# A change to a kernel

A Trainium2 kernel in raw Bass. Each change is traced through the code before it is run; then its result is given, and at the end why.

## The inputs

From the reference program:

~~~python
D_MODEL = 1024
BATCH = 1
SEQ = 256
DEPTH = 2
N_MIXERS = 3
D_PLE = 256
NORM_EPS = 1e-6
Q_BLOCK = 128
NEG_INF = -1e30
MLA_HEADS = 16
MLA_Q_RANK = 384
MLA_KV_RANK = 256
MLA_NOPE = 64
MLA_ROPE = 32
MLA_V = 64
ROPE_THETA = 10000.0
DIL_PATTERNS = ((128, 1), (512, 4), (2048, 16))
DIL_GROUPS = len(DIL_PATTERNS)
DIL_HEADS = 16
DIL_HEAD_DIM = 64
REL_BUCKETS = 32
REL_MAX_DIST = 2048
FOX_HEADS = 16
FOX_HEAD_DIM = 64
D_FF = -(-8 * D_MODEL // (3 * 256)) * 256
GRID_W = 64
CTX_LEN = 256
EPS = 1e-6
NEG_INF_2 = -1e30
DA_HEADS = 4
DA_HEAD_DIM = 64
DA_QK_WIDTH = DA_HEADS * 2 * DA_HEAD_DIM
DA_V_WIDTH = DA_HEADS * 2 * DA_HEAD_DIM
ROPE_AXIS = DA_HEAD_DIM // 2
ROPE_HALF = ROPE_AXIS // 2
SG_CHUNK = 128
SG_GROUPS = 4
SG_WIDTH = 512
SG_GROUP_DIM = SG_WIDTH // SG_GROUPS
NA_HEADS = 8
NA_HEAD_DIM = 64
NA_WIDTH = NA_HEADS * NA_HEAD_DIM
NA_ROWS_MAX = 8
NA_COLS = 16
N_BRANCH = 3
BRANCH_WIDTH = 512
OFF_KA = 0
OFF_VA = OFF_KA + DA_QK_WIDTH
OFF_KC = OFF_VA + DA_V_WIDTH
def setup_inputs(seed=0):
    out = dict(first_inputs(seed))
    for name, value in second_inputs(seed + 1).items():
        if name != "x":
            out[name + "_2"] = value
    return out
def setup_inputs(seed=0):
    import zlib
    import numpy as np
    out = dict(_drawn_inputs(seed))
    spreads = {}
    factors = {'b_ada_2': 4.078,
     'g_norm_mix_2': 8.0,
     'g_norm_ffn_2': 8.0,
     'da_lambda_2': 8.0,
     'da_subln_g_2': 8.0,
     'sg_ln_g_2': 8.0,
     'sg_ln_b_2': 8.0,
     'sg_b_2': 8.0,
     'na_rpb_2': 8.0,
     'moe_b_group_2': 8.0,
     'moe_b_router_2': 8.0,
     'g_final_2': 2.823}
    for name, (base, spread) in spreads.items():
        noise = np.random.default_rng([zlib.crc32(name.encode()), seed]).standard_normal(out[name].shape)
        drawn = base * np.exp(spread * noise) if base else spread * noise
        out[name] = jnp.asarray(drawn.astype(out[name].dtype))
    for name, factor in factors.items():
        out[name] = (out[name] * factor).astype(out[name].dtype)
    return out
~~~

## The kernel

This version passes the check below. Parts that the changes do not touch are left out, as marked.

~~~python
import math
from contextlib import ExitStack
import numpy as np
import concourse.bass as bass
from concourse import mybir
F32 = mybir.dt.float32
F32R = mybir.dt.float32r
I32 = mybir.dt.int32
U32 = mybir.dt.uint32
ALU = mybir.AluOpType
ACT = mybir.ActivationFunctionType
X = mybir.AxisListType.X
P = 128
D = 1024
KD = D // P
# ... lines 16 to 18 left out
DEPTH = 2
# ... lines 20 to 96 left out
    def next(self, sem, by=1):
# ... lines 98 to 101 left out
class Gemm:
    def __init__(self, w, k_tiles, chunks, tiles, split=False):
        self.w, self.k_tiles, self.chunks, self.tiles, self.split = w, k_tiles, chunks, tiles, split
        self.groups = [(k, min(KG, k_tiles - k)) for k in range(0, k_tiles, KG)]
        self.first, self.first_split, self.ends = [], [], []
def columns(c0, c1, width=BANK):
    return [(c, min(width, c1 - c)) for c in range(c0, c1, width)]
def build_program(nc, I, out):
    ctx = ExitStack()
    with ctx:
# ... lines 112 to 117 left out
        def sem(name):
            return ctx.enter_context(nc.semaphore(name))
# ... lines 120 to 140 left out
        pair = [ctx.enter_context(nc.psum_tensor(f"banks{2 * i}", [P, 2 * BANK], F32)) for i in range(4)]
# ... lines 142 to 164 left out
        def xT(kt, t, tiles=MAX_TILES):
# ... lines 166 to 175 left out
        def slot(c, kn, width, memory=None):
# ... lines 177 to 195 left out
        high_ready, low_ready = sem("weights_high_ready"), sem("weights_low_ready")
# ... lines 197 to 205 left out
        dve_step, act_step, pool_step = sem("vector_step"), sem("scalar_step"), sem("pool_step")
        s_ready, max_ready, p_ready = sem("scores_ready"), sem("max_ready"), sem("probs_ready")
        exp_ready = sem("exp_ready")
        pT_ready, pTs_ready = sem("probsT_ready"), sem("probsT_copied")
        o_ready, o_used = sem("attn_out_ready"), sem("attn_out_used")
        bias_in = [sem("bias_in_0"), sem("bias_in_1")]
        dil_scores, dil_max, dil_exp = sem("dil_scores_ready"), sem("dil_biased_max_ready"), sem("dil_exp_ready")
        dil_turned = {side_: sem("dil_turned_" + side_) for side_ in ("left", "right")}
        dil_copied = {side_: sem("dil_copied_" + side_) for side_ in ("left", "right")}
        dil_out, dil_out_used = sem("dil_out_ready"), sem("dil_out_used")
        na_bias_in = [sem(f"na_bias_in_{i}") for i in range(4)]
        na_bias_ready = sem("na_bias_masked")
        na_scores, na_max, na_exp = sem("na_scores_ready"), sem("na_max_ready"), sem("na_exp_ready")
        na_turned = [sem("na_turned_0"), sem("na_turned_1")]
        na_copied = [sem("na_copied_0"), sem("na_copied_1")]
        na_out, na_out_used = sem("na_out_ready"), sem("na_out_used")
        inverse_ready, inverse_turned, inverse_copied = (sem("inverse_" + n) for n in ("ready", "turned", "copied"))
        rows_split = sem("rows_split")
        spread_ready = sem("expert_slots_marked")
        ys_out = [sem("expert_y_out_0"), sem("expert_y_out_1")]
        xt_ready, xg_ready = sem("expert_xT_ready"), sem("expert_xT_copied")
        gu_ready, esig_ready, hd_ready = sem("expert_gate_up"), sem("expert_sigmoid"), sem("expert_hidden")
        hT_ready, hTs_ready = sem("expert_hiddenT"), sem("expert_hiddenT_copied")
        d_ready, y_ready = sem("expert_down"), sem("expert_y_copied")
        route_ready = sem("route_ready")
        zero_out = sem("zero_out")
        zeros_made, x_in = sem("zeros_made"), [sem(f"x_in_{t}") for t in range(LT)]
        gather_in = [sem(f"gather_in_{t}") for t in range(MAX_TILES)]
        weighed, x_turned = sem("first_expert_weighed"), sem("x_scaled_and_shifted")
        gated, halves_ready, summed, y_half = (sem("expert_" + n) for n in ("gated", "halves", "summed", "y_half"))
        ov = [{n: sem(f"over{i}_{n}") for n in ("marked", "vector_step", "w_in", "xT", "xT_copied", "gate_up", "halves", "summed",
                                               "sigmoid", "y_half", "hidden", "hiddenT", "hiddenT_copied", "down", "y_copied", "y_out")}
              for i in range(DEPTH)]
        final_ready = sem("final_ready")
        result_out = sem("result_out")
        scratch_out = sem("scratch_out")
        gates_in, ada_bias_in = sem("gates_in"), sem("ada_bias_in")
        low_saved, low_back = sem("x_low_saved"), sem("x_low_back")
# ... lines 244 to 249 stand in the diff
        g_ukv = Gemm(I["mla_w_ukv"][0], MLA_KVR // P, columns(0, MLA_H * (NOPE + MLA_V)), LT)
        g_mla_o = Gemm(I["mla_w_o"][0], KD, columns(0, D), LT, split=True)
        g_ff_in = [Gemm(I["ffn_w_in"][i], KD, columns(0, 2 * D_FF),
                        LT, split=True) for i in range(DEPTH)]
        g_ff_out = [Gemm(I["ffn_w_out"][i], D_FF // P, columns(0, D), LT, split=True) for i in range(DEPTH)]
        g_ple_g = [Gemm(I["ple_w_gate"][i], KD, columns(0, D), LT, split=True) for i in range(DEPTH)]
        g_ple_p = [Gemm(I["ple_w_proj"][i], D_PLE // P, columns(0, D), LT) for i in range(DEPTH)]
        g_dil = Gemm(I["dil_w_qkv"][0], KD, columns(0, DIL_G * 3 * D), LT, split=True)
        g_dil_o = Gemm(I["dil_w_o"][0], KD, columns(0, D), LT, split=True)
        ctx_tiles = [CT, 0]
        all_tiles = [LT + CT, LT]
        g_kv = [Gemm(I["w_in_2"][i], KD, columns(0, OFF_QA), MAX_TILES, split=True) for i in range(DEPTH)]
        g_qz = [Gemm(I["w_in_2"][i], KD, [columns(OFF_QA, OFF_GATE)[n] for n in (3, 2, 0, 1)], all_tiles[i], split=True)
                for i in range(DEPTH)]
        g_gate = [[Gemm(I["w_in_2"][i], KD, columns(OFF_GATE + b * D + n * BANK, OFF_GATE + b * D + (n + 1) * BANK),
                        all_tiles[i], split=True) for n in range(2) for b in range(3)] for i in range(DEPTH)]
        g_branch = [[Gemm(I["w_branch_2"][i, b], BANK // P, columns(n * BANK, (n + 1) * BANK), all_tiles[i],
                          split=True) for n in range(2) for b in range(3)] for i in range(DEPTH)]
        g_out = [Gemm(I["w_out_2"][i], KD, columns(0, D), all_tiles[i], split=True) for i in range(DEPTH)]
        left, right, low_a, low_b, mid_a = (A, 5632), (A, 15360), (A, 2048), (A, 9728), (A, 11776)
        x_lo, x_hi, y_hi, h_hi, first_a = (XT, 0), (XT, 2048), (Y, 2048), (H, 2048), (A, 0)
        behind_attention = [(left, right), (first_a, low_a), (low_b, mid_a), (y_hi, h_hi)]
        behind_ff = [(x_lo, x_hi), (left, right), (y_hi, h_hi), (low_a, low_b)]
        gaps = {
            "mla_o": (behind_attention, (7680, 17408, 17920, 4096)),
            "mid0": ([(left, right)], (17408,)),
            "ff0": (behind_ff, (17920, 14336, 14848, 4096)),
            "dil": ([(left, right), (low_a, low_b), (x_lo, x_hi), (mid_a, h_hi)], (4608, 5120, 7680, 13824)),
            "dil_o": (behind_attention, (7680, 17408, 17920, 4096)),
            "mid1": ([(left, right)], (17920,)),
            "ff1": (behind_ff, (7680, 14336, 14848, 4096)),
            "entry": ([(left, right), (low_a, low_b)], (13824, 4608)),
        }
        pieces = [(i, n) for i in range(DEPTH) for n in range(ADA_N)]
        ada, ada_place, ada_out, ada_turns, ada_number = {}, [], [], [], []
        ada_fills = Tally()
        for name, (places, outs) in gaps.items():
            ada[name] = list(range(len(ada_place), len(ada_place) + len(places)))
# ... lines 288 to 304 left out
        def chunks_of(g):
            return [(g, n) for n in range(len(g.chunks))]
        first_low_by_dve = [g_mla_o, g_dil, g_dil_o] + g_ff_in + g_ple_g + g_out
# ... lines 308 to 328 left out
        for i in range(DEPTH):
# ... lines 330 to 332 left out
            STREAM += chunks_of(g_out[i]) + [("experts", i)]
# ... lines 334 to 340 left out
        chunks, marks, split_ends = 0, Tally(), []
        last_high = []
        high_place, high_free = [], []
        in_upper = set()
        for g, n in STREAM:
            if g == "experts":
# ... lines 347 to 352 left out
                chunks += 6 * NE
# ... lines 354 to 361 left out
            g.first.append(chunks)
            g.first_split.append(len(split_ends))
# ... lines 364 to 367 left out
            chunks += len(g.groups)
# ... lines 369 to 371 left out
            if g.split:
                for end in g.ends[n]:
# ... lines 374 to 376 left out
                    high_free.append(split_ends[before[-1]] if before else None)
# ... lines 378 to 422 left out
        def logits_place(layer):
            return acc_place(g_out[layer].ends[1][-1][1] - all_tiles[layer] + 1)
# ... lines 425 to 514 left out
        def place(units, first):
            n = held(units)
            for u, unit in enumerate(units):
                unit.scores = ps[u % 4] if n == 4 else pair[u % 2]
                a = (2048 if first else 0) + u % n * (2048 // n)
                unit.probs = Y[:, a:a + 2048 // n]
                unit.pT = XT[:, u % 2 * 768:u % 2 * 768 + 768] if first else Y[:, 2048 + u % 2 * 768:2816 + u % 2 * 768]
# ... lines 522 to 529 left out
        def _(sp):
# ... lines 531 to 533 left out
            def take_slot(c):
# ... lines 535 to 539 left out
                elif slots[c] in (8, 9):
                    sp.wait_ge(*last_high[layer_now[0]][slots[c] - 8])
                elif slots[c] in (12, 13):
                    sp.wait_ge(route_x, route_steps(layer_now[0] + 1) - 2)
                elif slots[c] >= 10:
                    sp.wait_ge(route_x, route_steps(layer_now[0] + 1))
            def stream(g, n):
                col, width = g.chunks[n]
# ... lines 548 to 559 left out
            def fetch(which):
                for p in which:
# ... lines 562 to 567 left out
                    elif name == "dil_o":
                        sp.wait_ge(dil_out, 4 * N_PAIRS)
                    elif name in ("mid0", "mid1"):
                        sp.wait_ge(acc_ready, ada_number[ada[opening][0]])
                    elif name in ("ff0", "ff1"):
                        sp.wait_ge(acc_ready, (end_of(g_ff_in[i]), ada_number[ada[f"mid{i}"][0]], ada_number[ada[opening][3]],
                                               end_of(g_ff_out[i]))[n])
                    elif name == "dil":
# ... lines 576 to 599 left out
            def experts(layer):
# ... lines 601 to 611 left out
                for kind, e in order:
# ... lines 613 to 615 left out
                    elif kind == "gu":
# ... lines 617 to 647 left out
            for g, n in STREAM:
                if g == "experts":
                    experts(n)
                elif g == "fetch":
                    fetch(n)
                elif g == "context":
# ... lines 654 to 656 left out
                elif g == "ada":
# ... lines 658 to 665 left out
        def _(pe):
# ... lines 667 to 680 left out
                    pe.wait_ge(acc_used, before)
                return acc_place(n)
            def tr_bank():
                n = made.next(tr_ready) - 1
                if n >= 4:
                    pe.wait_ge(tr_used, n - 3)
                return ps[4 + n % 4]
            def copied():
                pe.wait_ge(tr_used, made.now(tr_ready))
            def group(g, lhs, banks, c, s, k0, kn, width, order):
                pe.wait_ge(high_ready, s + 1)
                wh, wl = high(s, kn, width), slot(c, kn, width, ring_r)
                for t in order:
                    if k0 == 0:
                        banks[t] = acc_bank()
                    for k in range(kn):
                        xh, xl = lhs(k0 + k, t)
                        nc.tensor.matmul(banks[t][:, 0:width], xh, wh[:, k, :], start=k0 + k == 0, stop=False)
                        nc.tensor.matmul(banks[t][:, 0:width], xl, wh[:, k, :], start=False, stop=False)
                pe.wait_ge(low_ready, s + 1)
                for t in order:
                    for k in range(kn):
                        last = nc.tensor.matmul(banks[t][:, 0:width], lhs(k0 + k, t)[0], wl[:, k, :],
                                                start=False, stop=k0 + k == g.k_tiles - 1)
                    if k0 + kn == g.k_tiles:
                        last.then_inc(acc_ready, 1)
                if k0 + kn < g.k_tiles:
                    last.then_inc(w_used, 1)
            def first_chunk(g, lhs, turned, inside=None):
                width = g.chunks[0][1]
                split = g.first_split[0]
                inside_bank = acc_bank() if inside is not None else None
                order = tile_order(g, 0)
                banks = {t: acc_bank() for t in order}
                for t in dict.fromkeys(t for t, _ in turned):
                    for i, (k0, kn) in enumerate(g.groups):
                        pe.wait_ge(high_ready, split + i + 1)
                        pe.wait_ge(tr_used, turned[t, k0 // 4])
                        wh = high(split + i, kn, width)
# ... lines 720 to 726 stand in the diff
                    pe.wait_ge(low_ready, split + i + 1)
                    wl = slot(chunk[0], kn, width, ring_r)
                    chunk[0] += 1
                    for t in order:
                        for k in range(kn):
                            last = nc.tensor.matmul(banks[t][:, 0:width], lhs(k0 + k, t)[0], wl[:, k, :],
                                                    start=False, stop=k0 + k == g.k_tiles - 1)
                        if k0 + kn == g.k_tiles:
                            last.then_inc(acc_ready, 1)
                    if k0 + kn < g.k_tiles:
                        last.then_inc(w_used, 1)
            def gate_ahead(g, lhs, layer, between):
                width = g.chunks[0][1]
                split = g.first_split[0]
                banks = [acc_bank() for _ in range(g.tiles)]
                for i, (k0, kn) in enumerate(g.groups):
                    pe.wait_ge(high_ready, split + i + 1)
                    pe.wait_ge(low_ready, split + i + 1)
                    wh, wl = high(split + i, kn, width), slot(chunk[0] + i, kn, width, ring_r)
                    for t in range(g.tiles):
                        for k in range(kn):
                            xh = lhs(k0 + k, t)[0]
                            nc.tensor.matmul(banks[t][:, 0:width], xh, wh[:, k, :], start=k0 + k == 0, stop=False)
                            nc.tensor.matmul(banks[t][:, 0:width], xh, wl[:, k, :], start=False, stop=False)
                between()
                pe.wait_ge(low_back, 16 * (layer + 1))
                for i, (k0, kn) in enumerate(g.groups):
                    wh = high(split + i, kn, width)
                    for t in range(g.tiles):
                        for k in range(kn):
                            last = nc.tensor.matmul(banks[t][:, 0:width], lhs(k0 + k, t)[1], wh[:, k, :],
                                                    start=False, stop=k0 + k == g.k_tiles - 1)
                        if k0 + kn == g.k_tiles:
                            last.then_inc(acc_ready, 1)
                    if k0 + kn < g.k_tiles:
                        last.then_inc(w_used, 1)
                chunk[0] += len(g.groups)
            def last_chunk(g, lhs, inside, behind):
                n = len(g.chunks) - 1
                width, split = g.chunks[n][1], g.first_split[n]
                lows = [slot(chunk[0] + i, kn, width, ring_r) for i, (_, kn) in enumerate(g.groups)]
                chunk[0] += len(g.groups)
                for t in range(g.tiles):
                    bank = acc_bank()
                    for i, (k0, kn) in enumerate(g.groups):
                        if t == 0:
                            pe.wait_ge(high_ready, split + i + 1)
                        wh = high(split + i, kn, width)
                        for k in range(kn):
                            xh, xl = lhs(k0 + k, t)
                            nc.tensor.matmul(bank[:, 0:width], xh, wh[:, k, :], start=k0 + k == 0, stop=False)
                            nc.tensor.matmul(bank[:, 0:width], xl, wh[:, k, :], start=False, stop=False)
                    inside(t)
                    for i, (k0, kn) in enumerate(g.groups):
                        if t == 0:
                            pe.wait_ge(low_ready, split + i + 1)
# ... lines 783 to 787 left out
                        elif t == g.tiles - 1:
                            last.then_inc(w_used, 1)
                    behind(t)
            def product_chunk(g, n, lhs, turned=None, inside=None):
# ... lines 792 to 794 left out
                col, width = g.chunks[n]
                banks = {}
                for i, (k0, kn) in enumerate(g.groups):
                    if g.split:
                        group(g, lhs, banks, chunk[0], g.first_split[n] + i, k0, kn, width, tile_order(g, n))
# ... lines 800 to 803 left out
                    for t in range(g.tiles):
                        if k0 == 0:
                            banks[t] = acc_bank()
                        for k in range(kn):
                            last = nc.tensor.matmul(banks[t][:, 0:width], lhs(k0 + k, t), w[:, k, :],
# ... lines 809 to 813 left out
            def product(g, lhs, after=None, turned=None, inside=None):
# ... lines 815 to 821 left out
                for n in range(len(g.chunks)):
# ... lines 823 to 826 left out
                behind(len(g.chunks) - 1)
# ... lines 828 to 872 left out
            def attention(units):
# ... lines 874 to 916 left out
                for u in range(len(units)):
                    if u + ahead < len(units):
                        scores(u + ahead)
                    first = wide(units) or units[u].kind == "diff"
                    if u >= 1 and first:
                        values(u - 1)
                    turn_probs(u)
                    if u >= 1 and not first:
# ... lines 925 to 1193 left out
            for i in range(DEPTH):
# ... lines 1195 to 1235 left out
                product_chunk(g_out[i], 0, x_late, turned)
# ... lines 1237 to 1243 left out
                def logits(t):
                    pe.wait_ge(route_x, seen.next(route_x, 2))
                    dst = logits_place(i)[:, t * 36:(t + 1) * 36]
                    if t == 0:
                        pe.wait_ge(acc_used, g_out[i].ends[1][-1][1] - tiles + 1)
# ... lines 1249 to 1265 left out
                last_chunk(g_out[i], x_late, turn_before, logits_before)
                logits(tiles - 2)
                turn_out(tiles - 1)
                turn_back(tiles - 2)
                logits(tiles - 1)
                turn_back(tiles - 1)
                seen.next(route_x, 2)
                pe.wait_ge(src_ready, seen.next(src_ready))
                bank = tr_bank()
                def ranks(a, b):
                    return bank[:, a * NE:b * NE].rearrange("p (t e) -> p t e", e=NE)
                nc.tensor.matmul(bank[:, 0:NE], upper, ar(RT, NE), start=True, stop=True)
                for t in range(tiles):
                    nc.tensor.matmul(ranks(t + 1, tiles + 1), ones[:, :],
                                            ar(RT + t * NE, NE).unsqueeze(1).broadcast_to([P, tiles - t, NE]),
                                            start=t == 0, stop=False)
                nc.tensor.matmul(bank[:, NE:tiles * NE], upper, ar(RT + NE, (tiles - 1) * NE), start=False,
                                 stop=True).then_inc(tr_ready, 1)
                experts(i)
        @block.scalar
        def _(act):
            seen, made = Tally(), Tally()
            steps = [0]
            u_base = [0]
            def link(ins):
                steps[0] += 1
                ins.then_inc(act_step, 1)
                act.wait_ge(act_step, steps[0])
            def answer(dst, src, func, scale=1.0):
                act.wait_ge(act_req, seen.next(act_req))
                nc.scalar.activation(dst, src, func, scale=scale).then_inc(act_rep, 1)
            def answer_sum(dst, src, col):
                act.wait_ge(act_req, seen.next(act_req))
                nc.scalar.activation(dst, src, ACT.Square, accum_out=small[:, col:col + 1]).then_inc(act_rep, 1)
            def roots(n):
                answer(small[:, 32:32 + n], small[:, 16:16 + n], ACT.Sqrt)
            def high_parts(g, n, only=None):
                for i, (k0, kn) in enumerate(g.groups):
                    if only is not None and i != only:
# ... lines 1305 to 1311 stand in the diff
                for n in range(len(g.chunks)):
                    high_parts(g, n)
            def ada_copy(p):
                act.wait_ge(acc_ready, ada_number[p])
                act.wait_ge(acc_used, ada_number[p] - 1)
                nc.scalar.activation(ada_row(p), acc_place(ada_number[p]), ACT.Copy).then_inc(acc_used, 1)
            def attention(units):
                base = u_base[0]
                def copy_probs(u):
                    unit = units[u]
                    act.wait_ge(pT_ready, base + u + 1)
                    if u >= 2:
                        act.wait_ge(o_ready, base + u - 1)
                    n = len(unit.values) * P
                    nc.scalar.activation(unit.pT[:, 0:n], turned_probs(units, u)[:, 0:n],
                                         ACT.Copy).then_inc(pTs_ready, 1)
                for u, unit in enumerate(units):
                    act.wait_ge(max_ready, base + u + 1)
                    if u >= held(units):
                        act.wait_ge(pT_ready, base + u - held(units) + 1)
                    for m in range(len(unit.maps)):
                        c = stat(units, u, m)
                        last = nc.scalar.activation(unit.probs[:, m * BANK:m * BANK + unit.n_keys],
                                                    unit.scores[:, m * BANK:m * BANK + unit.n_keys], ACT.Exp,
                                                    bias=small[:, 64 + c:65 + c], scale=unit.scale,
                                                    accum_out=small[:, 80 + c:81 + c])
                    last.then_inc(exp_ready, 1)
                    if u >= 1:
                        copy_probs(u - 1)
                copy_probs(len(units) - 1)
                u_base[0] += len(units)
            def neighbourhood(layer):
                steps, base = na_steps(layer), na_before(layer)
                for n, (j, t) in enumerate(steps):
                    width = na_keys(t)[1] * P
                    for m in range(2):
                        act.wait_ge(na_max, 2 * (base + n) + m + 1)
                        if n >= 2:
                            act.wait_ge(na_turned[m], base + n - 1)
# ... lines 1351 to 1455 left out
            for n in range(len(g_dil.chunks)):
# ... lines 1457 to 1537 left out
            for layer in range(DEPTH):
# ... lines 1539 to 1567 left out
                for n in range(6):
                    following = g_gate[layer][n + 1] if n < 5 else g_out[layer]
# ... lines 1570 to 1574 left out
                high_parts(g_out[layer], 1)
# ... lines 1576 to 1622 left out
        def _(pool):
# ... lines 1624 to 1648 left out
            def low_parts(g, only=None):
                for n, (_, width) in enumerate(g.chunks):
                    if only is not None and n not in only or n == 0 and g in first_low_by_dve:
                        continue
                    for i, (k0, kn) in enumerate(g.groups):
                        c, s = g.first[n] + i, g.first_split[n] + i
                        pool.wait_ge(high_ready, s + 1)
                        nc.gpsimd.tensor_tensor(slot(c, kn, width, ring_r), slot(c, kn, width),
                                                high(s, kn, width), ALU.subtract).then_inc(low_ready, 1)
            def after_turn():
                pool.wait_ge(port_free, seen.next(port_free))
            def close_block(i, g_o):
                after_turn()
                low_parts(g_o)
                after_turn()
                low_parts(g_ff_in[i], [1])
                row(I["norm_g"][i, 3])
                load(ar(PLE, 512).rearrange("p (k t) -> p k t", k=2), I["p_t"][i].rearrange("(k p) t -> p k t", p=P))
                low_parts(g_ff_in[i], range(2, D_FF // FF_PIECE))
                low_parts(g_ff_out[i])
# ... lines 1669 to 1673 left out
                low_parts(g_ple_g[i])
# ... lines 1675 to 1688 left out
            low_parts(g_dil)
# ... lines 1690 to 1698 left out
            for layer in range(DEPTH):
# ... lines 1700 to 1702 left out
                low_parts(g_kv[layer], [0])
# ... lines 1704 to 1706 left out
                low_parts(g_kv[layer], [1, 2, 3])
# ... lines 1708 to 1717 left out
                            nc.gpsimd.dma_start(dst.rearrange("p (r c) -> p r c", r=4), src).then_inc(na_bias_in[k % 4], 16)
                def mask_bias(k):
                    pool.wait_ge(na_bias_in[k % 4], 64 * (layer * 2 + k // 4 + 1))
                    for m in range(2):
                        b = na_bias(k, m)[:, 0:SEQ].rearrange("p (r c) -> p r c", r=4)
                        ins = nc.gpsimd.tensor_tensor(b, C[:, C_NAMASK:C_NAMASK + GRID_W].unsqueeze(1).broadcast_to(
                            [P, 4, GRID_W]), b, ALU.subtract)
                    ins.then_inc(na_bias_ready, 1)
                for k in range(4):
                    load_bias(k)
                row(I["sg_ln_g_2"][layer], 512)
                row(I["sg_ln_b_2"][layer], 512, 512)
                load(ar(SG_W, 512).rearrange("q (g p) -> q g p", g=4), I["sg_wt"][layer].rearrange("g q p -> q g p"))
                low_parts(g_qz[layer])
                for k in range(4):
                    mask_bias(k)
                row(I["da_subln_g_2"][layer], P)
                if layer == 0:
                    pool.wait_ge(zeros_made, 16)
                    nc.gpsimd.dma_start(ys_dram[NE * CAP:, :].rearrange("(r p) d -> p r d", p=P),
                                        zeros_dram.unsqueeze(1).broadcast_to([P, MAX_OVER * CAP // P, D])
                                        ).then_inc(zero_out, 16)
                base = na_before(layer)
                for k in range(4, len(biased)):
                    pool.wait_ge(na_max, 2 * (base + biased[k - 4]) + 2)
                    load_bias(k)
                    mask_bias(k)
                low_parts(g_gate[layer][0])
                pool.wait_ge(na_out, base + len(na_steps(layer)))
                nc.gpsimd.dma_start(A_r[:, XL:XL + KD * MAX_TILES * P], low_dram).then_inc(low_back, 16)
                pool.wait_ge(scratch_out, 16 * (DEPTH + DIL_G + layer + 1))
                nc.gpsimd.dma_start(GT[:, :], gate_dram[layer].partition_broadcast(P)).then_inc(gates_in, 16)
                after_turn()
                low_parts(g_branch[layer][0])
                low_parts(g_gate[layer][1])
                load(router_w.rearrange("p (k n) -> p k n", k=KD), I["router_w"][layer].rearrange("(k p) n -> p k n", p=P))
                load(vrow[:, 0:36], I["router_b"][layer].partition_broadcast(P))
                for n in range(2, 6):
                    low_parts(g_branch[layer][n - 1])
# ... lines 1757 to 1763 stand in the diff
                else:
                    row(I["g_final_2"])
                if layer == 0:
                    pool.wait_ge(zero_out, 16)
                for e in range(NE):
                    pool.wait_ge(y_ready, b + e + 1)
                    nc.gpsimd.dma_start(ys_dram[e * CAP:(e + 1) * CAP, :], A[own(e), E_Y:E_Y + D]).then_inc(ys_out[e % 2], 16)
                for par in range(2):
                    pool.wait_ge(ys_out[par], 16 * (layer + 1) * NE // 2)
                over, n_over = ov[layer], tiles * P * 2 // CAP
                pool.wait_ge(route_ready, layer + 1)
                some = pool.value_load(route_i[0:1, 0:1], min_val=0, max_val=n_over)
                with pool.If(some > 0):
                    with pool.Fori(0, n_over) as j:
                        pool.wait_ge(over["y_copied"], counted(pool, j + 1))
                        nc.gpsimd.dma_start(ys_dram[bass.ds(j * CAP + NE * CAP, CAP), :],
                                            A[0:CAP, E_Y:E_Y + D]).then_inc(over["y_out"], 16)
                        pool.wait_ge(over["y_out"], counted(pool, 16 * j + 16))
                for t in range(tiles):
                    for k in range(2):
                        c = k * MAX_TILES + t
                        nc.gpsimd.indirect_dma_start(
                            out=ar(YG + (t * 2 + k) * D, D), out_offset=None, in_=ys_dram[:, :],
                            in_offset=bass.IndirectOffsetOnAxis(ap=route_u[:, c:c + 1], axis=0)
                        ).then_inc(gather_in[t], 16)
        @block.vector
        def _(dve):
            seen, made = Tally(), Tally()
            tt, ts, stt = nc.vector.tensor_tensor, nc.vector.tensor_scalar, nc.vector.scalar_tensor_tensor
            copy, red = nc.vector.tensor_copy, nc.vector.tensor_reduce
            def v(ins, signal=dve_step):
                ins.then_inc(signal, 1)
                dve.wait_ge(signal, made.next(signal))
            def started(ins):
                ins.then_inc(dve_step, 1)
                made.next(dve_step)
            def say(signal):
                v(nc.vector.memset(small[:, 255:256], 0.0), signal)
            def product_bank():
# ... lines 1803 to 1839 left out
                        r = rows(step)[:, :width]
                        if root is not None:
                            root(step)
                        if scaled:
                            v(ts(r, src(step), small[:, 48 + step:49 + step], None, ALU.mult), src_ready)
                        else:
                            say(src_ready)
                    if step == 0:
                        continue
                    t = step - 1
                    for g in range(0, k_tiles, 4):
                        n = min(4, k_tiles - g)
                        d = dst(g // 4, t, n)
                        if gain is None and split is None:
                            copy_turned(d)
                            continue
                        bank = turned_bank()[:, 0:n * P].rearrange("p (k c) -> p k c", k=n)
                        if by_act:
                            dve.wait_ge(x_turned, seen.next(x_turned))
                            parts(*split(g // 4, t, n))
                            continue
                        if gain is None:
                            parts(*split(g // 4, t, n)[:2], bank)
                            continue
                        x = d if split is None else split(g // 4, t, n)[2]
                        done = dve_step if split is not None else tr_used
                        if shift is None:
                            v(tt(x, bank, spread(gain(t)[:, g:g + n], n, P), ALU.mult), done)
                        for k in range(n if shift is not None else 0):
                            ins = ts(x[:, k, :], bank[:, k, :], gain(t)[:, g + k:g + k + 1],
                                     shift(t)[:, g + k:g + k + 1], ALU.mult, ALU.add)
                            if k < n - 1:
                                started(ins)
                            else:
                                v(ins, done)
                        if split is not None:
                            parts(*split(g // 4, t, n)[:2], x)
            def norm_turn(tiles, src, dst, k_tiles=KD, gain=None, shift=None, split=None):
                for t in range(tiles):
# ... lines 1879 to 1889 stand in the diff
            def x2_parts(g, t, n):
                return [m.rearrange("p (k t c) -> p k t c", k=KD, t=LT)[:, 4 * g:4 * g + n, t, :]
                        for m in (XT_r[:, 0:2048], XT_r[:, 2048:], XT[:, 2048:])]
            def x4(g, t, n):
                return xT4(g, t, MAX_TILES, n)
            def x4_parts(low_r, low):
                def places(g, t, n):
                    return [m.rearrange("p (k t c) -> p k t c", k=KD, t=MAX_TILES)[:, 4 * g:4 * g + n, t, :]
                            for m in (XT_r[:, :], low_r, low)]
                return places
            def attention(units):
                def row_max(u):
                    unit = units[u]
                    dve.wait_ge(s_ready, seen.next(s_ready))
                    if unit.kind == "diff":
                        c = 64 + stat(units, u)
                        v(red(small[:, c:c + 2], unit.scores.rearrange("p (m k) -> p m k", m=2)[:, :, 0:unit.n_keys], X,
                              ALU.max, negate=True), max_ready)
                        return
                    for m in range(len(unit.maps)):
                        c = 64 + stat(units, u, m)
                        last = m == len(unit.maps) - 1
                        scores = unit.scores[:, m * BANK:m * BANK + unit.n_keys]
                        v(red(small[:, c:c + 1], scores, X, ALU.max, negate=True),
                          max_ready if last and unit.scale == 1.0 else dve_step)
                        if unit.scale != 1.0:
                            v(ts(small[:, c:c + 1], small[:, c:c + 1], unit.scale, None, ALU.mult), max_ready)
                def combine(u):
                    unit = units[u]
                    dve.wait_ge(exp_ready, seen.next(exp_ready))
                    c = 80 + stat(units, u)
                    if unit.kind == "diff":
                        n = unit.n_keys
                        v(nc.vector.reciprocal(small[:, c + 1:c + 2], small[:, c + 1:c + 2]))
                        v(stt(small[:, c + 1:c + 2], small[:, c + 1:c + 2], small[:, 96:97], small[:, c:c + 1],
                              ALU.mult, ALU.mult))
                        v(stt(unit.probs[:, 0:n], unit.probs[:, BANK:BANK + n], small[:, c + 1:c + 2],
                              unit.probs[:, 0:n], ALU.mult, ALU.add), p_ready)
                    v(nc.vector.reciprocal(small[:, c:c + 1], small[:, c:c + 1]))
# ... lines 1929 to 2045 left out
            def evict_product(g, n, dst):
                width = g.chunks[n][1]
# ... lines 2048 to 2050 left out
            def copy_product(g, dst):
                for n in range(len(g.chunks)):
# ... lines 2053 to 2122 left out
            def close_block(i, g_o):
                turn(LT, y_tile, x2, scaled=False, split=x2_parts)
                first_low_parts(g_o)
# ... lines 2126 to 2130 left out
                first_low_parts(g_ff_in[i])
# ... lines 2132 to 2152 left out
                first_low_parts(g_ple_g[i])
# ... lines 2154 to 2277 left out
            for n in range(1, len(g_ukv.chunks)):
# ... lines 2279 to 2294 left out
            first_low_parts(g_dil)
# ... lines 2296 to 2422 left out
            for layer in range(DEPTH):
# ... lines 2424 to 2441 left out
                for n in range(4):
# ... lines 2443 to 2448 left out
                    for t in tile_order(g_kv[layer], n):
# ... lines 2450 to 2453 left out
                        elif n in (0, 2):
# ... lines 2455 to 2502 left out
                for n in range(2, 4):
# ... lines 2504 to 2508 left out
                    for t in tile_order(g_qz[layer], n):
# ... lines 2510 to 2513 left out
                        elif n == 2:
# ... lines 2515 to 2535 left out
                rstd(4 * tiles, P)
                loaded()
                v(ts(brow[:, 0:P], brow[:, 0:P], 1.0 - lam_init, None, ALU.mult))
                for t in range(tiles):
                    for h in range(4):
                        y = ar(YA + t * 512 + h * P, P)
                        v(stt(y, y, small[:, 48 + t * 4 + h:49 + t * 4 + h], brow[:, 0:P], ALU.mult, ALU.mult))
                say(port_free)
                say(src_ready)
                def branch_parts(k):
                    for t in range(tiles):
                        dst = A_r[:, YT:YT + 6144].rearrange("p (k t c) -> p k t c", k=12, t=MAX_TILES)
                        low = A_r[:, BRANCH[k] + t * 512:BRANCH[k] + (t + 1) * 512]
                        parts(dst[:, k * 4:k * 4 + 4, t, :], low.rearrange("p (k c) -> p k c", k=4),
                              turned_bank()[:, :].rearrange("p (k c) -> p k c", k=4))
                branch_parts(0)
                for n in range(6):
                    half, b = n // 3, n % 3
                    for t in range(tiles):
                        bank = product_bank()
                        v(copy(ar(MERGED_SIG + t * 512, BANK), bank[:, :]), acc_used)
                        say(act_req)
                    if n < 2:
                        branch_parts(n + 1)
                    if n == 0:
                        say(misc_ask)
                        say(misc_ask)
                    for t in range(tiles):
                        bank = product_bank()
                        answered()
                        y = y_tile(t)[:, half * BANK:(half + 1) * BANK]
                        sg = ar(MERGED_SIG + t * 512, BANK)
                        if b == 0:
                            v(tt(y, bank[:, :], sg, ALU.mult), acc_used)
                        else:
                            v(tt(rows(0)[:, 0:BANK], bank[:, :], sg, ALU.mult), acc_used)
                            v(tt(y, y, rows(0)[:, 0:BANK], ALU.add), src_ready if n == 5 else dve_step)
                for t in range(tiles):
                    for g in range(2):
# ... lines 2575 to 2580 stand in the diff
                    a = (which * 2 + t // LT) * D + half * BANK
                    return GT[:, a:a + BANK]
                for t in range(tiles):
                    bank = product_bank()
                    v(tt(hs[:, t * BANK:(t + 1) * BANK], bank[:, :], gate(0, t, 0), ALU.mult), acc_used)
                for t in range(tiles):
                    part = h_tile(t)[:, 0:BANK]
                    v(tt(part, part, hs[:, t * BANK:(t + 1) * BANK], ALU.add))
                def second_half(t):
                    bank = product_bank()
                    v(tt(rows(t)[:, 0:BANK], bank[:, :], gate(0, t, 1), ALU.mult), acc_used)
                    part = h_tile(t)[:, BANK:D]
                    v(tt(part, part, rows(t)[:, 0:BANK], ALU.add), h_ready)
                def scale(t):
                    root_of(t, 48 + t)
                    v(ts(rows(t), h_tile(t), small[:, 48 + t:49 + t], None, ALU.mult), src_ready)
                def release(t):
                    for _ in range(2):
                        turned_bank()
                        dve.wait_ge(route_x, seen.next(route_x))
                        say(tr_used)
                def release_last():
                    turned_bank()
                    bank = turned_bank()
                    t = tiles - 1
                    for k in range(4, KD):
                        last = ts(xT(k, t), bank[:, (k - 4) * P:(k - 3) * P], gain_column(layer, 1, t, k),
                                  ada_bank(layer, 2)[:, t // LT, k:k + 1], ALU.mult, ALU.add)
                        if k < KD - 1:
                            started(last)
                    last.then_inc(route_x, 1)
                    dve.wait_ge(route_x, seen.next(route_x, 2))
                    say(tr_used)
                    say(tr_used)
                def copy_back(t):
                    for g in range(2):
                        dst = ar(XTOK + t * D, D).rearrange("p (r q) -> p r q", r=KD)[:, :, g * 64:(g + 1) * 64]
                        v(copy(dst, turned_bank()[:, :].rearrange("p (q r) -> p r q", r=KD)), tr_used)
                def rt(n, width=NE):
# ... lines 2620 to 2660 left out
                first, second, tmp, both = rt(7), rt(8), rt(9), rt(0)
                first_max(first, masked, iota, tiles, NE, tmp, 172)
                v(stt(masked, first, 2 * NEG, masked, ALU.mult, ALU.add))
                first_max(second, masked, iota, tiles, NE, tmp, 176)
                v(tt(both, first, second, ALU.add), src_ready)
# ... lines 2666 to 2671 left out
                def pick(k, m, values):
                    v(tt(tmp, (first, second)[k], values, ALU.mult))
# ... lines 2674 to 2788 left out
~~~

## The check

Each version is built for the chip and then run in the instruction-level simulator with its race detector on. The run must end, and the outputs must be finite and agree with the reference within bounds. A version can fail by a data race, a semaphore race, a deadlock, NaN or inf, wrong values, a read of memory that it has not written, or a refusal by the build. The simulator fills memory that was never written with NaN and refuses most reads of bytes that still belong to an earlier tile.

## Change 1, to the kernel above

~~~diff
--- before.py
+++ after.py
@@ -244,6 +244,7 @@
         port_free = sem("vector_port_free")
         sq_ready, h_ready = sem("squares_ready"), sem("hidden_ready")
         route_x, logits_ready = sem("route_x_ready"), sem("logits_ready")
+        out_high_used = sem("output_weights_high_used")
         skew_out, rpb_out = sem("bias_rows_repeated"), sem("rpb_rows_repeated")
         g_mla_a = Gemm(I["mla_w_a"][0], KD, columns(0, MLA_QR + MLA_KVR + ROT), LT)
         g_uq = Gemm(I["mla_w_uq"][0], MLA_QR // P, columns(0, MLA_H * MLA_DK), LT)
@@ -720,7 +721,9 @@
                         for k in range(kn):
                             xh, xl = lhs(k0 + k, t)
                             nc.tensor.matmul(banks[t][:, 0:width], xh, wh[:, k, :], start=k0 + k == 0, stop=False)
-                            nc.tensor.matmul(banks[t][:, 0:width], xl, wh[:, k, :], start=False, stop=False)
+                            last = nc.tensor.matmul(banks[t][:, 0:width], xl, wh[:, k, :], start=False, stop=False)
+                        if g in g_out and t == g.tiles - 1:
+                            last.then_inc(out_high_used, 1)
                 if inside is not None:
                     ada_piece(inside, inside_bank)
                 for i, (k0, kn) in enumerate(g.groups):
@@ -1305,7 +1308,10 @@
                         continue
                     c, s, width = g.first[n] + i, g.first_split[n] + i, g.chunks[n][1]
                     act.wait_ge(w_in[slots[c]], 16 * turns[c])
-                    if high_free[s]:
+                    if g in g_out and n == 1:
+                        act.wait_ge(out_high_used, 2 * g_out.index(g) + i + 1)
+                        act.wait_ge(low_ready, g.first_split[0] + i + 1)
+                    elif high_free[s]:
                         act.wait_ge(*high_free[s])
                     nc.scalar.activation(high(s, kn, width), slot(c, kn, width), ACT.Copy).then_inc(high_ready, 1)
             def all_high_parts(g):
@@ -1757,7 +1763,6 @@
                     low_parts(g_gate[layer][n])
                 low_parts(g_branch[layer][5])
                 after_turn()
-                low_parts(g_out[layer])
                 b = layer * NE
                 if layer + 1 < DEPTH:
                     row(I["da_lambda_2"][layer + 1].rearrange("a b -> (a b)"), 256)
@@ -1879,11 +1884,13 @@
                     square_sum(src(t), t, k_tiles * P)
                 rstd(tiles, k_tiles * P)
                 turn(tiles, src, dst, k_tiles, True, gain, shift, split)
-            def first_low_parts(g):
+            def low_parts(g, n):
                 for i, (k0, kn) in enumerate(g.groups):
-                    c, s, width = g.first[0] + i, g.first_split[0] + i, g.chunks[0][1]
+                    c, s, width = g.first[n] + i, g.first_split[n] + i, g.chunks[n][1]
                     dve.wait_ge(high_ready, s + 1)
                     tt(slot(c, kn, width, ring_r), slot(c, kn, width), high(s, kn, width), ALU.subtract).then_inc(low_ready, 1)
+            def first_low_parts(g):
+                low_parts(g, 0)
                 say(port_free)
             def x2(g, t, n):
                 return xT4(g, t, LT, n)
@@ -2575,6 +2582,7 @@
                         bank = turned_bank()[:, :].rearrange("p (k c) -> p k c", k=4)
                         parts(*x4_parts(A_r[:, XL:XL + 4096], ar(XL, 4096))(g, t, 4)[:2], bank)
                 first_low_parts(g_out[layer])
+                low_parts(g_out[layer], 1)
                 say(arena_free)
                 dve.wait_ge(gates_in, 16 * (layer + 1))
                 def gate(which, t, half):
~~~

### Trace

1. The hunks, in order.
- A semaphore `out_high_used` is added.
- PE `first_chunk`: the low-activation matmul is bound to `last`. For a Gemm in `g_out` it increments `out_high_used` once per group when `t == g.tiles - 1`.
- ACT `high_parts`: for `g_out` chunk 1, `high_free[s]` gives way to `out_high_used >= 2*index+i+1` and `low_ready >= g.first_split[0]+i+1`. This touches the `high` buffer.
- Pool: `low_parts(g_out[layer])` is removed. The `after_turn()` before it stays.
- DVE: the loop becomes `low_parts(g, n)`, and `first_low_parts` calls it with 0 and then does `say(port_free)`.
- DVE: `low_parts(g_out[layer], 1)` is placed before `say(arena_free)`. It touches the ring slots and `low_ready`.

2. Are all `low_ready` increments still there? The removed Pool call skipped n == 0, because `first_low_by_dve` contains `g_out`. It therefore made only chunk 1's increments. `columns(0, D)` gives two chunks, 0 and 1. DVE now does chunk 1 with the same `c`, `s`, `width` and one increment per group. The total is unchanged, so PE's `low_ready, split + i + 1` in `last_chunk` is still met.

3. Does the refactor lose a signal? The context line `say(port_free)` now falls under `def first_low_parts`, after `low_parts(g, 0)`. One signal per call remains and Pool's kept `after_turn()` consumes it. The new direct call to `low_parts(..., 1)` sends no `port_free`, and no Pool wait was added for one. The counts agree.

4. How many times does `out_high_used` rise? `g.groups` for 8 k-tiles depends on `KG`, whose value is in left-out lines. The index `turned[t, k0 // 4]` and the four-k-tile `parts` pieces fit groups at k0 = 0 and 4, hence two. With two groups, layer 0 brings it to 1 after group 0 of the last tile and 2 after group 1. ACT waits for 1 and 2. Layer 1 brings 3 and 4, and ACT waits for 2+0+1 = 3 and 2+1+1 = 4. `Gemm` has no `__eq__` in its printed body, so `g in g_out` and `g_out.index(g)` go by identity.

5. Does the branch run at all? PE calls `product_chunk(g_out[i], 0, x_late, turned)`, and the lines that hand it to `first_chunk` are left out. `first_chunk` takes exactly `turned`. Its outer loop walks the distinct t of `turned`, where every tile of `order` must appear, since each gets a start only there. So `t == g.tiles - 1` occurs once per group, with tiles 4 for layer 0 and 2 for layer 1.

6. Does that increment cover all reads of `high` for the group? It covers them if tile `tiles - 1` is last in `turned`. The construction of `turned` is left out. DVE produces the turned parts by `for t in range(tiles): for g in range(2)`, and a PE order unlike that would wait on later `tr_used` values first. In ascending order, layer 0 runs t = 0 (groups 0, 1), t = 1, t = 2, then t = 3 group 0 with the increment, then t = 3 group 1 with the increment. The Trainium skill's TensorE page states that MATMULs start and complete in program order, and an increment attached to a matmul fires on completion. All earlier tiles' reads of group i are then over. The later low pass uses `wl` and `lhs(...)[0]`, not `wh`.

7. Can ACT overwrite `high` before DVE has subtracted it? DVE reads `high(s)` for chunk 0 group i and then increments `low_ready`. That is the (first_split[0]+i+1)-th increment, and ACT waits for exactly that. Can another engine's increment reach this value instead? Pool's earlier ones end with `g_branch[layer][5]`. PE waited for those before branch 5's `acc_ready`, which DVE waited for in `product_bank()` before starting chunk 0. All earlier increments have therefore landed. DVE's chunk 1 increments come after its chunk 0 ones on one FIFO engine.

8. Is the memory of chunk 1's `high` indeed chunk 0's or older? `high_place` and `in_upper` are filled in left-out lines. With two alternating places, s0+2+i reuses the place of s0+i, which step 7 and `out_high_used` cover. With more places, the previous user is older still, or is chunk 0 group 0 for chunk 1 group 1, and PE order together with the `low_ready` wait covers it. The printed `high_free` stores the end of the last earlier user, which fits this replacement.

9. Is there a cycle, now that DVE waits for `high_ready` of chunk 1?
- DVE waits for ACT, ACT waits for `out_high_used`, and PE waits for `tr_used` of all turned parts. DVE made those in the loop just before.
- PE also needs `high_ready` of chunk 0, from earlier ACT work, and four accumulator banks. DVE emptied those with the `acc_used` of the n == 5 loop.
- ACT's second wait is on DVE's `first_low_parts`, which is issued earlier.
- ACT's sigmoid requests of n = 5 were issued earlier as well.
- The weights of chunk 1 come before `("experts", i)` in `STREAM`. If their ring slot is held by chunk 0, PE frees it after `low_ready` of chunk 0, already made by DVE.
No edge goes to a DVE instruction after the new call.

10. Could `arena_free`, now later, be needed for chunk 1? Its waiters are left out. The printed `take_slot` shows waits on `last_high` and `route_x`, and `stream` handles chunk 1 before the experts. No printed wait links `arena_free` to chunk 1, so no cycle is shown.

11. Are the ring slots safe under the new writer? ACT reads the slot and increments `high_ready`. DVE waits `s + 1`, then writes `slot(..., ring_r)` from the slot and `high`. PE reads after `low_ready`. The next SP load of the slot follows PE's use. Operands are fp32 SBUF tiles with a float32r output, the same form as chunk 0, legal for VectorE.

12. What did the removed Pool work hold back? After `after_turn()`, Pool now goes to `row(I["da_lambda_2"]...)` or `row(I["g_final_2"])` sooner. The printed reader of the earlier row is `brow[:, 0:P]` in the `stt` loop, each step under `v`, long before the `port_free` that Pool has waited for. The old bytes of `brow[:, 0:P]` are no longer needed. The expert stores wait for `y_ready`.

13. Does Pool's next `low_ready` increment, `low_parts(g_kv[1], [0])`, race with DVE's chunk 1 increments? Pool first waits for `y_ready` of layer 0. PE reaches `experts(i)` only after `last_chunk` has waited for chunk 1's `low_ready`, so they are ordered. Likewise ACT's next write over chunk 1's `high` follows PE's use, which follows DVE's read.

14. Is there a same-engine hazard around the new DVE instructions? Before them come chunk 0's subtracts on other slots. The ACT wait chains chunk 1's `high` write after chunk 0's read. After them comes `say(arena_free)`, a memset of `small[:, 255:256]`, disjoint. The added semaphore stands against the 256 on the core, of which some are reserved; the full total cannot be formed, and the growth is one.

15. Weighing: no fault is met in the printed lines. The riskiest access is ACT's earlier write of chunk 1's `high` over chunk 0's. It is closed by `act.wait_ge(out_high_used, ...)` for PE's reads and `act.wait_ge(low_ready, g.first_split[0] + i + 1)` for DVE's. What remains open is the group count, the order in `turned` and the high places, all in left-out lines and all consistent with the printed constants. The forecast is a pass.

Verdict before the run: it passes the check (chance of passing: 86 in 100).

### Result

The version passed the check.

## Why change 1 passed

A near version failed with a data race:

~~~text
RaceCondition: Single-core race (core 0)
WRITE(weights_high_r_50) without proper synchronization with prior op READ(weights_high_r_50) which is DVE instruction #1337, but this WRITE is only synchronized with DVE instructions through #1334.
Prior Instruction I-21541 : DVE TensorTensor wait:S[weights_high_ready]>=155 out=[dt.float32r@weight_ring_r_49_set+2048:[[8192, 128], [1, 2048]]] in=[dt.float32@weight_ring_set+2048:[[8192, 128], [1, 2048]], dt.float32r@weights_high_r_50_set:[[4096, 128], [1, 2048]]] op=AluOpType.subtract  update:S[weights_low_ready]++1
[cut]
~~~

From that version to this one:

~~~diff
--- before.py
+++ after.py
@@ -1311,4 +1311,5 @@
                     if g in g_out and n == 1:
                         act.wait_ge(out_high_used, 2 * g_out.index(g) + i + 1)
+                        act.wait_ge(low_ready, g.first_split[0] + i + 1)
                     elif high_free[s]:
                         act.wait_ge(*high_free[s])
~~~

The weak place is the shared `high` buffer. ACT's `high_parts` for `g_out` chunk 1 overwrites chunk 0's rounded weights, which have two readers.

PE reads them in `first_chunk`. `last.then_inc(out_high_used, 1)` on the last tile's final high matmul covers that reader, since matmuls complete in program order (Trainium skill, TensorE page). DVE reads them in the chunk 0 subtract. PE's high matmuls do not wait for that subtract, only for `high_ready`, `tr_used` and, through `acc_bank()`, `acc_used`, so `out_high_used` says nothing about it.

The near version had only that PE count. Its message names the DVE subtract waiting for `weights_high_ready` >= 155 and reading 2048 elements of `weights_high_r_50`, with the WRITE synchronized only through DVE #1334, short of #1337. The writer is not named. Likely it is ACT's chunk 1 group 0 copy, because the one differing line stands in front of it.

`act.wait_ge(low_ready, g.first_split[0] + i + 1)` supplies the missing edge: that value is reached by DVE's subtract of the same group of chunk 0. The deciding rule comes from the message: an overwrite by one engine's compute instruction must be synchronized with every prior reader among the other engines' compute instructions.

On a chip. No chip run of this version is shown, and a pass in the simulator leaves that open.

The trace in hindsight. The forecast was right, and for the real cause. Step 7 decided it by asking whether ACT could overwrite `high` before DVE's subtract, and step 15 ranked it as the riskiest access.

Step 11 is false in "Operands are fp32 SBUF tiles": the message prints the `high` input as float32r and only the slot input as float32. The operation stays legal.

Steps 4, 6 and 8 rested on left-out lines: `KG`, the order in `turned`, and the high places. The message's 2048 elements at width 512 give four k-tiles, hence two groups for eight k-tiles. Its partition stride of 4096 fits two such places in that tensor. The pass finds no fault in the `turned` order or in the later `arena_free` of step 10, without printing either.

To carry over. When a weight buffer's overwrite is moved earlier onto a new semaphore, list every engine that reads the old contents. A count from the matmuls does not cover a subtract on VectorE that the matmuls do not wait for.
